# A change to a kernel

A Trainium2 kernel in raw Bass. Each change is traced through the code before it is run; then its result is given, and at the end why.

## The inputs

From the reference program:

~~~python
D_MODEL = 2048
BATCH = 1
SEQ = 256
DEPTH = 1
DEC_BATCH = 8
DEC_SEQ = 1
PAST_LEN = 2048
PAGE_SIZE = 128
N_HEADS = 8
HEAD_DIM = 64
V_DIM = 2 * HEAD_DIM
ATTN_QK_WIDTH = N_HEADS * 2 * HEAD_DIM
ATTN_V_WIDTH = N_HEADS * V_DIM
SSM_WIDTH = D_MODEL // 2
SSM_GROUP = 16
N_GROUPS = SSM_WIDTH // SSM_GROUP
STATE_DIM = 64
D_FF = 5504
CONV_W = 3
NUM_BUCKETS = 32
MAX_EXACT = NUM_BUCKETS // 2
MAX_DISTANCE = 128
Q_BLOCK = 128
LN_EPS = 1e-5
NEG_INF = -1e30
Q_END = ATTN_QK_WIDTH
K_END = 2 * ATTN_QK_WIDTH
V_END = K_END + ATTN_V_WIDTH
U_END = V_END + SSM_WIDTH
GA_END = U_END + D_MODEL
IN_WIDTH = GA_END + D_MODEL
kernel_name = 'diffattn_s5_gated_convffn_deepnorm_step'
~~~

The reference program's inputs, by name, type and shape:

~~~text
x_prompt: float32 [1, 256, 2048]
x_sample: float32 [8, 1, 2048]
cache_k: float32 [1, 160, 128, 8, 2, 64]
cache_v: float32 [1, 160, 128, 8, 128]
state_ssm_re: float32 [1, 8, 64, 64]
state_ssm_im: float32 [1, 8, 64, 64]
state_conv: float32 [1, 8, 2, 11008]
page_table: int32 [8, 16]
rel_bias: float32 [32, 8]
w_in: float32 [1, 2048, 8192]
lambda_q1: float32 [1, 64]
lambda_k1: float32 [1, 64]
lambda_q2: float32 [1, 64]
lambda_k2: float32 [1, 64]
subln_g: float32 [1, 128]
ssm_a_re: float32 [1, 64, 64]
ssm_a_im: float32 [1, 64, 64]
ssm_log_dt: float32 [1, 64]
ssm_b_re: float32 [1, 64, 64, 16]
ssm_b_im: float32 [1, 64, 64, 16]
ssm_c_re: float32 [1, 64, 16, 64]
ssm_c_im: float32 [1, 64, 16, 64]
ssm_d: float32 [1, 1024]
w_glu: float32 [1, 1024, 1024]
w_proj_attn: float32 [1, 1024, 2048]
w_proj_ssm: float32 [1, 1024, 2048]
w_out: float32 [1, 2048, 2048]
ln1_g: float32 [1, 2048]
ln1_b: float32 [1, 2048]
w_up: float32 [1, 2048, 11008]
conv_w: float32 [1, 3, 11008]
conv_b: float32 [1, 11008]
w_down: float32 [1, 5504, 2048]
ln2_g: float32 [1, 2048]
ln2_b: float32 [1, 2048]
~~~

## The kernel

This version passes the check below. Parts that the changes do not touch are left out, as marked.

~~~python
from contextlib import ExitStack
import numpy as np
import concourse.bass as bass
from concourse import mybir
ALU = mybir.AluOpType
ACT = mybir.ActivationFunctionType
AX = mybir.AxisListType
F32 = mybir.dt.float32
I32 = mybir.dt.int32
F32R = mybir.dt.float32r
P = 128
D = 2048
T = 256
B = 8
N = T + B
H = 8
HD = 64
PAGES = 16
POOL_PAGES = 160
KW = H * 2 * HD
SW = 1024
G = 64
S = 64
C = 16
PAIRS = G // 2
FF = 5504
FT = FF // P
KT = D // P
HT = SW // P
NB = 32
SLOTS = 4
# ... lines 32 to 40 left out
OH_TOEP, OH_PAGE, OH_NEW = 0, 384, 384 + PAGES * P
# ... lines 42 to 60 left out
def wait(eng, sem, value):
    if isinstance(value, int) and value <= 0:
        return
    eng.wait_ge(sem, value)
class Chain:
# ... lines 66 to 71 left out
    def wait(self, n=None):
        wait(self.eng, self.sem, self.base + (self.n if n is None else n))
# ... lines 74 to 76 left out
    def leave(self, turns):
        assert self.n == self.per, (self.n, self.per)
        self.base, self.n = self.outer + turns * self.per, 0
def build(nc, a, out, scratch):
    with ExitStack() as ctx:
        def sb(name, cols, dt=F32, rows=P):
# ... lines 83 to 85 left out
        w_in, w_glu, w_pa, w_ps, w_out, w_up, w_down = (
# ... lines 87 to 101 left out
        GATES = 2 * KT * N
# ... lines 103 to 110 left out
        gd = sb("gates", 11264)
        big = sb("big", FT * N)
        mm = sb("matrices", KT * N)
        att = sb("att", H * N)
# ... lines 115 to 117 left out
        par_rows = sb("parameter_rows", 4 * P)
# ... lines 119 to 121 left out
        q_s = sb("q_sample", H * B)
# ... lines 123 to 125 left out
        ln_rows = xf[:, 0:4 * P]
        score, prob = mm[:, KW:KW + 272], mm[:, KW + 272:KW + 544]
        multiples_i = q_s[:, 0:32].bitcast(I32)
        bank = [ctx.enter_context(nc.psum_tensor(f"bank{i}", [P, 512], F32)) for i in range(8)]
        def slot(j, kt):
            return ring[:, (j * KT + kt) * P:(j * KT + kt + 1) * P]
# ... lines 132 to 137 left out
        def xtile(k):
            return xt[:, k * N:(k + 1) * N]
        x3 = xt[:, :].rearrange("p (k n) -> p k n", n=N)
        x_rows = big[:, 0:3 * D].rearrange("p (c d) -> p c d", c=3)
        k_ring = [big[:, i * KW:(i + 1) * KW] for i in range(4)]
# ... lines 143 to 147 left out
        gate = gd[:, 0:GATES]
# ... lines 149 to 159 left out
        u_all = gcut(HT * N)
        q_t, k_t, v_t, u_t = gcut(N), gcut(N), gcut(N), gcut(N)
        s_sb, p_sb = gcut(768), gcut(768)
        p_diff, p_diff_t = gcut(384), gcut(384)
        v_rows, k_rows = gcut(256), gcut(256)
# ... lines 165 to 171 left out
        mst = bcut(512)
        ang = bcut(2048)
        MT = mm[:, 0:HT * 512].rearrange("p (t c) -> p t c", t=HT)
# ... lines 175 to 181 left out
        def sems(*names):
            return [sem(n) for n in names]
        wh_ready, wh_used, wl_ready, hn_ready = sems("weights_hi_ready", "weights_hi_used", "weights_lo_ready",
                                                     "h_unsplit_ready")
        ring_in = sems(*(f"weights_in{j}" for j in range(SLOTS)))
        k_in = sems(*(f"k_in{j}" for j in range(4)))
        v_in = sems(*(f"v_in{j}" for j in range(4)))
        xs_in, tab_in, par_in, st_in = sems("x_in", "table_in", "params_in", "state_in")
        rows_in, b_in, c_in, x0_in, page_in = sems("scan_rows_in", "b_in", "c_in", "x0_in", "pages_in")
        toep_out, toep_in = sems("toeplitz_out", "toeplitz_in")
        kv_stored, out_stored, upr_stored, y_stored = sems("kv_stored", "out_stored", "up_rows_stored", "y_stored")
        x_zero, rel_ready, const_ready, mt_zero = sems("x_rows_zeroed", "rel_ready", "constants_ready", "matrices_zeroed")
        bpad_zero, mult_ready = sems("b_padding_zeroed", "angle_multiples")
        tr, tr_used = sems("setup_transposed", "setup_copied")
        s5_tr, s5_used, s5_act, s5_dve = sems("s5_transposed", "s5_copied", "s5_act_steps", "s5_dve_steps")
        kv_zero, lam_exp = sems("kv_new_zeroed", "lambda_exp")
        pool_c, dve_c, act_c = sems("pool_chain", "dve_chain", "act_chain")
        slot_done, z_read, zv_read = sems("m_tiles_done", "m_tiles_read_by_act", "m_tiles_read_by_dve")
        kt_done, kt_read, vt_done, vt_read = sems("k_transposed", "k_rows_copied", "v_transposed", "v_rows_copied")
# ... lines 201 to 208 stand in the diff
            "diag_q_ready", "q_broadcast", "q_broadcast_copied", "kq_ready", "kq_reduced")
        smax_ready, gmax_ready, ssub_ready, sexp_ready, lsum_ready, lsum_done, spv_done, v_used, o_read = sems(
            "page_max_ready", "global_max_ready", "shifted_ready", "sample_exp_ready", "page_sum_ready",
            "denominator_ready", "sample_pv_done", "v_pages_used", "sample_out_read")
        w_ready, o_copied, ocomb_done = sems("map_weights_ready", "sample_pv_copied", "sample_out_done")
        gelu_act, gelu_dve = sems("gelu_act", "gelu_dve")
        sq_ready, ms_done, root_ready, att_ready, glu_t, ssm_ready, merged_ready, r_ready = sems(
            "squares_ready", "mean_squares", "roots_ready", "att_ready", "glu_tanh", "ssm_ready", "merged_ready",
            "residual_ready")
        mean_done, cent_ready, csq_ready, var_done, std_ready, norm_ready, h_ready = sems(
            "mean_done", "centred", "centred_squares", "var_done", "std_ready", "normalised", "h_ready")
        tap0, tap_done, th_ready, th_used, hid_ready = sems("tap0", "taps_done", "tanh_ready", "tanh_used", "hidden_ready")
        upt_done, upt_read, yt_done, yt_read = sems(
            "up_rows_transposed", "up_rows_copied", "y_transposed", "y_copied")
        block = ctx.enter_context(nc.Block())
        L1, L2 = 4 * H, 8 * H
        GLU, PROJ, OUT = L2 + HT, L2 + HT + KT, L2 + HT + 2 * KT
        UP = OUT + 2 * FT
        SPLIT_UP, SPLIT_DOWN = OUT - GLU, UP - GLU
        @block.sync
        def _(sp):
            def load_slot(n, j, *parts, split=False):
                if split:
                    sp.wait_ge(wl_ready, n - SLOTS - GLU + 1)
                else:
                    wait(sp, slot_done, n - SLOTS + 1)
                k0 = 0
                for w, rows, col in parts:
                    src = w[0:rows, bass.ds(col, P)].rearrange("(k p) m -> p k m", p=P)
                    sp.dma_start(slot3(j, k0, k0 + rows // P), src).then_inc(ring_in[j], 16)
                    k0 += rows // P
# ... lines 240 to 251 left out
            for n, name in enumerate(("ssm_c_re", "ssm_c_im")):
                rows = c_rows[:, n * 1024:(n + 1) * 1024].rearrange("p (t e s) -> p t e s", t=HT, e=2)
# ... lines 254 to 279 left out
            sp.dma_start(mm[0:NB + 1, 0:OH_COLS], a["buckets"]).then_inc(tab_in, 16)
            sp.wait_ge(rel_ready, 1)
            sp.dma_start(small[0:NB, 32:32 + H], a["rel_bias"]).then_inc(tab_in, 16)
            sp.dma_start(page_no[0:1, :], a["page_table"].rearrange("(o b) g -> o (b g)", o=1)).then_inc(page_in, 16)
            sp.dma_start(out["conv_sample"][0, :, 0, :], a["state_conv"][0, :, 1, :]).then_inc(out_stored, 16)
            load_slot(2, 2, (w_in, D, 2 * SW))
            load_slot(3, 3, (w_in, D, 3 * SW))
            sp.wait_ge(tr_used, 22)
            sp.dma_start(scratch, toep_rows[0:H, :].unsqueeze(1).to_broadcast([H, P, 384])).then_inc(toep_out, 16)
            sp.wait_ge(toep_out, 16)
            b3 = bias.rearrange("p (h x) -> p h x", h=H)
            sp.dma_start(b3[:, :, 0:256],
                         bass.AP(scratch.tensor, P - 1, [[383, P], [384 * P, H], [1, 256]])).then_inc(toep_in, 16)
# ... lines 293 to 317 stand in the diff
                    if values:
# ... lines 319 to 326 stand in the diff
            for r, name in enumerate(("ssm_re_sample", "ssm_im_sample")):
                for h in range(2):
                    sp.dma_start(out[name][h * P:(h + 1) * P, :],
# ... lines 330 to 332 left out
            load_batch(1, True, True)
            with sp.Fori(2, B) as b:
                load_batch(b, True, True)
            load_batch(B, False, True)
            with sp.Fori(0, HT // 4) as i:
                for j in range(4):
                    load_slot(L2 + 4 * i + j, j, (w_glu, SW, i * 4 * P + j * P))
            def load_proj(i, split=True):
                for j in range(4):
                    load_slot(GLU + 4 * i + j, j, (w_pa, SW, i * 4 * P + j * P), (w_ps, SW, i * 4 * P + j * P),
                              split=split)
            load_proj(0, False)
            with sp.Fori(1, KT // 4) as i:
# ... lines 346 to 353 left out
            def store_up(n, pairs):
                sp.wait_ge(upt_read, n + 1)
                for v in range(2):
                    rows = up_rows.rearrange("r (q v m) -> r v q m", q=2, v=2)[:, v, 0:pairs, :]
                    cols = bass.ds(v * FF + n * 2 * P, pairs * P)
# ... lines 359 to 381 left out
            for c in range(3):
                sp.wait_ge(yt_read, 4 * c + 4)
                rows = big[:, c * D:(c + 1) * D]
# ... lines 385 to 393 left out
        def _(pool):
# ... lines 395 to 407 left out
            pool.tensor_copy(small[:, 320:352], multiples_i[:, 0:32]).then_inc(mult_ready, 1)
            pool.memset(kv_new[:, :], 0.0).then_inc(bpad_zero, 1)
            pool.wait_ge(tr, 24)
            pool.memset(MT[:, :, 256:512], 0.0).then_inc(mt_zero, 1)
# ... lines 412 to 415 left out
            pool.wait_ge(s5_used, 10)
            ang4 = ang.rearrange("p (r q e) -> p r q e", r=2, q=PAIRS)
            def rotation(t, p):
                n = 4 * t + p
                def fine(r):
                    return ang4[:, r, bass.ds(n, 1), 0:16].to_broadcast([P, 16, 16])
                def coarse(r):
                    return ang4[:, r, bass.ds(n, 1), 16:32].rearrange("p o e -> p e o").to_broadcast([P, 16, 16])
                cos, sin = (tab[p % 2][:, r * 256:(r + 1) * 256].rearrange("p (a b) -> p a b", a=16) for r in range(2))
                t1, t2, t3, t4 = (ptmp[:, k * 256:(k + 1) * 256].rearrange("p (a b) -> p a b", a=16) for k in range(4))
                wait(pool, tab_ready, n)
                ch.did(pool.tensor_tensor(t1, coarse(0), fine(0), ALU.mult))
                ch.did(pool.tensor_tensor(t2, coarse(1), fine(1), ALU.mult))
                ch.did(pool.tensor_tensor(t3, coarse(1), fine(0), ALU.mult))
                ch.did(pool.tensor_tensor(t4, coarse(0), fine(1), ALU.mult))
                wait(pool, xs_ready, n - 1)
                ch.wait()
# ... lines 433 to 441 stand in the diff
                ch.enter(t, 1, 20)
                s5_tile(t)
            ch.leave(HT - 1)
            pool.wait_ge(c_done, 4 * HT)
            pool.wait_ge(xf_read, 4 * HT)
            def score_products(b):
                for p in range(PAGES + 1):
                    if p < PAGES:
                        pool.wait_ge(k_in[p % 4], 16 * (4 * b + p // 4 + 1))
# ... lines 451 to 453 left out
                    keys = k_ring[p % 4] if p < PAGES else k_new
                    pool.tensor_tensor(kq[p % 2], keys, q_all, ALU.mult).then_inc(kq_ready, 1)
                pool.wait_ge(smax_ready, b + 1)
                pool.partition_all_reduce(small[:, 528:544], small[:, 512:528], P,
                                          bass.bass_isa.ReduceOp.max).then_inc(gmax_ready, 1)
            for b in range(B):
                score_products(b)
            def low(m, off, k_tiles):
                pool.wait_ge(wh_ready, m + 1)
                pool.wait_ge(slot_done, GLU + m - 1)
                cols = slice((off % 2) * KT * P, (off % 2) * KT * P + k_tiles * P)
                pool.tensor_tensor(w_lo[:, cols].bitcast(F32R), slot3(off % SLOTS, 0, k_tiles).rearrange("p k m -> p (k m)"),
                                   w_hi[:, cols], ALU.subtract).then_inc(wl_ready, 1)
            with pool.Fori(0, SPLIT_DOWN // 4) as i:
# ... lines 468 to 471 left out
            with pool.Fori(0, KT // 4) as i:
# ... lines 473 to 476 left out
        def _(pe):
            def transpose(dst, src):
                k = src.shape[0]
                return pe.transpose(dst, src, ident[0:k, 0:k])
            pe.wait_ge(const_ready, 7)
            pe.wait_ge(xs_in, 32)
            for k in range(KT):
                wait(pe, tr_used, k - 3)
# ... lines 485 to 520 stand in the diff
            last.then_inc(s5_tr, 1)
            pe.wait_ge(c_in, 64)
            for k in range(4):
                wait(pe, s5_used, k - 2)
                for t in range(2):
                    for r in range(2):
                        at = r * 1024 + (2 * k + t) * P
# ... lines 528 to 533 stand in the diff
                last = transpose(bank[5][:, k * PAIRS:(k + 1) * PAIRS], yg[0:PAIRS, (9 + k) * P:(10 + k) * P])
            last.then_inc(s5_tr, 1)
            pe.wait_ge(s5_dve, 4)
            for k in range(4):
                pe.wait_ge(s5_used, 3 + k)
                for t in range(2):
                    for r in range(2):
                        at = r * 1024 + (2 * k + t) * P
# ... lines 542 to 561 stand in the diff
                pe.matmul(bank[6][:, 0:N], mst[rows, 0:P], u_t[rows, :], start=True, stop=True)
                pe.matmul(bank[7][:, 0:N], mst[rows, P:2 * P], u_t[rows, :], start=True, stop=True).then_inc(b_done, 1)
# ... lines 564 to 569 stand in the diff
                                     x_st[p % 2][:, r * N:(r + 1) * N], start=(r == 0), stop=(r == 1))
                last.then_inc(c_done, 1)
            def scores(i):
                pe.wait_ge(z_read, 4 * i + 2)
                wait(pe, pv_read, i)
                wait(pe, max_ready, i)
                for j in range(2):
                    rows = slice(64 * j, 64 * j + 64)
                    pe.matmul(bank[4 + j][:, 0:256], q_t[rows, P:2 * P], k_t[rows, 0:T], start=True, stop=True)
                    last = pe.matmul(bank[4 + j][:, 256:384], q_t[rows, 0:P], k_t[rows, 0:P], start=True, stop=True)
                last.then_inc(sc_done, 1)
            def to_rows(src, done, free, count):
                wait(pe, free, count)
# ... lines 583 to 628 stand in the diff
            for r in range(2):
                last = transpose(bank[2][0:PAIRS, r * P:(r + 1) * P], xf4[:, r, 0, :])
            last.then_inc(xft, 1)
# ... lines 632 to 638 left out
            pe.wait_ge(y_ready, HT)
            pe.wait_ge(pv_read, H)
# ... lines 641 to 645 left out
            def gate_part(b, r, c):
                if c == 0:
                    pe.wait_ge(z_read, L1 + 4 * b + r - 1)
                    pe.wait_ge(ring_in[r], 16 * (H + b + 1))
                for k in range(4 * c, 4 * c + 4):
                    last = pe.matmul(bank[r % 2][:, 0:N], slot(r, k), xtile(k), start=(k == 0), stop=(k == KT - 1))
                if c == 3:
                    last.then_inc(slot_done, 1)
# ... lines 654 to 657 left out
            def page_pv(b, p):
# ... lines 659 to 663 left out
                values = v_ring[p % 4] if p < PAGES else v_new
                for g in range(2):
                    last = pe.matmul(bank[4 + g][0:16, :], prob[:, p * 16:(p + 1) * 16], values[:, g * 512:(g + 1) * 512],
                                     start=(p == 0), stop=(p == PAGES))
                last.then_inc(v_used if p < PAGES else spv_done, 1)
# ... lines 669 to 676 left out
            def decode(b, scored, summed, more=True):
                if summed:
                    denominators(b - 1)
                for r in range(4):
# ... lines 681 to 687 stand in the diff
                if summed:
                    page_pv(b - 1, PAGES)
                    combine(b - 1)
# ... lines 691 to 693 left out
            with pe.Fori(2, B - 1) as b:
# ... lines 695 to 704 left out
            y_tiles = [yg[:, k * N:(k + 1) * N] for k in range(HT)]
            pe.wait_ge(gelu_dve, 2)
            with pe.Fori(0, 2) as i:
                for j in range(4):
                    pe.wait_ge(z_read, L2 + 4 * i + j - 1)
# ... lines 710 to 791 left out
            for c in range(3):
                for g in range(4):
                    n = 4 * c + g
                    wait(pe, yt_read, n - 3)
                    for k in range(4):
                        if c == 0:
                            pe.wait_ge(h_ready, KT + 4 * g + k + 1)
                        tile = xtile(4 * g + k)[:, c * P:min(N, (c + 1) * P)]
# ... lines 800 to 802 left out
        def _(act):
            def copy(dst, src, scale=1.0):
                return act.activation(dst, src, ACT.Copy, scale=scale)
# ... lines 806 to 812 left out
            act.wait_ge(s5_dve, 2)
            act.activation(row(6), row(10), ACT.Sin, scale=TWO_PI_DOWN).then_inc(s5_act, 1)
            act.activation(row(7), row(5), ACT.Sin, scale=-TWO_PI_DOWN, bias=small[0:PAIRS, 4:5]).then_inc(s5_act, 1)
# ... lines 816 to 827 stand in the diff
            act.wait_ge(s5_dve, 7)
            for r, src in enumerate((att[:, 1024:2048], att[:, 0:1024])):
                if r == 0:
                    act.activation(ang[:, 0:1024], src, ACT.Sin, scale=-TWO_PI_DOWN, bias=small[:, 4:5]).then_inc(s5_act, 1)
                else:
# ... lines 833 to 839 stand in the diff
                     x_st[p % 2].rearrange("p (r n) -> p r n", r=2)[:, :, T - 1:N]).then_inc(xf_read, 1)
            def exps(i):
                act.wait_ge(max_ready, i + 1)
                wait(act, pd_ready, i)
                for blk, cols in enumerate((slice(0, 256), slice(256, 384))):
                    for j in range(2):
                        k = 2 * blk + j
                        src = s_sb[:, 384 * j + cols.start:384 * j + cols.stop]
                        dst = p_sb[:, 384 * j + cols.start:384 * j + cols.stop]
# ... lines 849 to 896 stand in the diff
            copy(x0_rows[:, :], bank[5][:, :]).then_inc(xft_read, 1)
            gelu_t = mm[:, H * N:2 * H * N]
            act.wait_ge(y_ready, HT)
            act.wait_ge(mst_ready, HT)
            act.activation(gelu_t, yg[:, :], ACT.Square).then_inc(gelu_act, 1)
            act.wait_ge(gelu_dve, 1)
            act.activation(gelu_t, gelu_t, ACT.Tanh, scale=0.7978845608028654).then_inc(gelu_act, 1)
            def query(b):
                act.wait_ge(qb_done, b + 1)
                wait(act, kq_ready, 17 * b)
                copy(q_all[:, 0:512], bank[2][:, :], HD ** -0.5)
                copy(q_all[:, 512:1024], bank[3][:, :], HD ** -0.5).then_inc(qb_ready, 1)
            def copy_sums(b):
                act.wait_ge(spv_done, b + 1)
                wait(act, ocomb_done, b)
                copy(o_rows[:, 0:512], bank[4][0:16, :])
                copy(o_rows[:, 512:1024], bank[5][0:16, :]).then_inc(o_copied, 1)
# ... lines 914 to 920 stand in the diff
                    act.activation(gate[:, bass.ds((4 * b + r) * N, N)], bank[r % 2][:, 0:N], ACT.Tanh,
                                   scale=0.5).then_inc(z_read, 1)
                if summed:
# ... lines 924 to 926 left out
            query(0)
            decode(0, False)
            with act.Fori(1, B - 1) as b:
# ... lines 930 to 934 left out
            act.activation(sq, att[:, :], ACT.Square).then_inc(sq_ready, 1)
# ... lines 936 to 939 left out
            def high(g, off, branch=False, k_tiles=KT):
                g, j = g + off // SLOTS, off % SLOTS
                base = 16 * (2 * H + 2)
                act.wait_ge(ring_in[j], (g + 1) * 32 + base if branch else (g + 1) * 16 + base + 16 * 4)
                wait(act, wh_used, 4 * g + j - 1)
                wait(act, wl_ready, 4 * g + j - 1)
                act.activation(w_hi[:, (j % 2) * KT * P:(j % 2) * KT * P + k_tiles * P].bitcast(F32R),
                               slot3(j, 0, k_tiles).rearrange("p k m -> p (k m)"), ACT.Copy).then_inc(wh_ready, 1)
            for j in range(HT):
                act.wait_ge(slot_done, L2 + j + 1)
                wait(act, ssm_ready, j - 1)
                act.activation(big[:, 4352 + (j % 2) * N:4352 + (j % 2 + 1) * N], bank[j % 2][:, 0:N], ACT.Tanh,
                               scale=0.25).then_inc(z_read, 1)
                if j >= HT - 2:
                    high(0, j - HT + 2, True)
            def norm(ln):
# ... lines 956 to 961 left out
                for k in range(KT):
# ... lines 963 to 965 left out
                    act.activation(xtile(k) if ln else h_tmp[k % 4], xtile(k), ACT.Identity,
                                   scale=ln_par[:, 32 * ln + k:32 * ln + k + 1],
# ... lines 968 to 1006 left out
            first = SPLIT_DOWN // 4
# ... lines 1008 to 1017 left out
        def _(dve):
# ... lines 1019 to 1063 left out
            for k in range(4):
                dve.wait_ge(s5_tr, 2 + k)
                src = bank[4 + (1 + k) % 4][:, :].rearrange("p (t r q g c) -> p t r q g c", t=2, r=2, q=4, g=2)
                dst = MT[:, 2 * k:2 * k + 2, 256:512].rearrange("p t (r q g c) -> p t r q g c", r=2, q=4, g=2)
                for t in range(2):
                    for g in range(2):
                        rows = slice(64 * g, 64 * g + 64)
# ... lines 1071 to 1081 left out
            for r, ((x, y), op) in enumerate((((fr, fi), ALU.subtract), ((fi, fr), ALU.add))):
                ch.did(dve.tensor_tensor(w0, b_re, x, ALU.mult))
                link(dve.tensor_tensor(w1, b_im, y, ALU.mult))
                for g in range(2):
                    rows = slice(64 * g, 64 * g + 64)
                    dst = kv_new[rows, r * 1024:(r + 1) * 1024].rearrange("p (q c) -> p q c", c=2 * C)[:, :, g * C:(g + 1) * C]
# ... lines 1088 to 1119 left out
            def states(t, p):
                n = 4 * t + p
                q = bass.ds(n, 1)
                def par(k):
                    return scan_par[:, bass.ds(k * PAIRS + n, 1)]
                def old(r):
                    return x04[:, r, :, q].rearrange("p b o -> p (b o)")
                cos, sin = tab[p % 2][:, 0:256], tab[p % 2][:, 256:512]
                re, im = bank[6], bank[7]
                x_re, x_im = x_st[p % 2][:, 0:N], x_st[p % 2][:, N:2 * N]
                s_re, s_im = small[:, 400:408], small[:, 408:416]
                dve.wait_ge(tab_ready, n + 1)
                dve.wait_ge(b_done, n + 1)
                wait(dve, xs_ready, n)
                ch.did(dve.tensor_tensor(rot[0], re[:, 0:T], cos, ALU.mult))
                n1 = ch.did(dve.tensor_tensor(rot[1], im[:, 0:T], sin, ALU.mult))
                ch.did(dve.tensor_tensor(rot[2], im[:, 0:T], cos, ALU.mult))
                n2 = ch.did(dve.tensor_tensor(rot[3], re[:, 0:T], sin, ALU.mult))
                ch.did(dve.scalar_tensor_tensor(s_re, old(0), par(2), re[:, T:N], ALU.mult, ALU.add))
                dve.scalar_tensor_tensor(s_im, old(1), par(2), im[:, T:N], ALU.mult, ALU.add).then_inc(b_read, 1)
                ch.wait(n1)
                n1 = ch.did(dve.tensor_tensor(z_re, rot[0], rot[1], ALU.add))
                ch.wait(n2)
                n2 = ch.did(dve.tensor_tensor(z_im, rot[2], rot[3], ALU.subtract))
                decay = par(0).to_broadcast([P, T])
                ch.wait(n1)
                n1 = ch.did(dve.tensor_tensor_scan(y_re, decay, z_re, 0.0, ALU.mult, ALU.add))
                ch.wait(n2)
                n2 = ch.did(dve.tensor_tensor_scan(y_im, decay, z_im, 0.0, ALU.mult, ALU.add))
                wait(dve, c_done, n - 1)
                wait(dve, xf_read, n - 1)
                dve.wait_ge(b_read, n + 1)
                ch.did(dve.scalar_tensor_tensor(x_re[:, T:N], old(1), par(6), s_re, ALU.mult, ALU.add))
                ch.did(dve.scalar_tensor_tensor(x_im[:, T:N], old(0), par(3), s_im, ALU.mult, ALU.add))
                ch.wait(n1)
                ch.did(dve.tensor_tensor(rot[0], y_re, cos, ALU.mult))
                ch.did(dve.tensor_tensor(rot[2], y_re, sin, ALU.mult))
                ch.wait(n2)
                n1 = ch.did(dve.tensor_tensor(rot[1], y_im, sin, ALU.mult))
                n2 = ch.did(dve.tensor_tensor(rot[3], y_im, cos, ALU.mult))
                ch.wait(n1)
                ch.did(dve.tensor_tensor(x_re[:, 0:T], rot[0], rot[1], ALU.subtract))
                ch.wait(n2)
                dve.tensor_tensor(x_im[:, 0:T], rot[2], rot[3], ALU.add).then_inc(xs_ready, 1)
            def maxima(i):
                dve.wait_ge(sc_done, i + 1)
                wait(dve, exp_done, i)
                for j in range(2):
                    n1 = ch.did(dve.scalar_tensor_tensor(
                        s_sb[:, 384 * j:384 * (j + 1)], bank[4 + j][:, 0:384], HD ** -0.5,
                        bias3[:, bass.ds(i, 1), :].rearrange("p o x -> p (o x)"), ALU.mult, ALU.add))
                ch.wait(n1)
                s3 = s_sb.rearrange("p (j x) -> p j x", j=2)
                ch.did(dve.tensor_reduce(small[:, 420:422], s3[:, :, 0:256], AX.X, ALU.max, negate=True))
                dve.tensor_reduce(small[:, 422:424], s3[:, :, 256:384], AX.X, ALU.max, negate=True).then_inc(max_ready, 1)
            def differences(i):
                dve.wait_ge(exp_done, i + 1)
                wait(dve, pdt_done, i)
                link(dve.reciprocal(small[:, 428:432], small[:, 424:428]))
                second = small[:, 428:432].rearrange("p (k j) -> p k j", j=2)[:, :, 1]
                n1 = ch.did(dve.tensor_scalar(second, second, small[:, 25:26], None, ALU.mult))
                ch.did(dve.tensor_scalar(p_diff[:, 0:256], p_sb[:, 0:256], small[:, 428:429], None, ALU.mult))
                n2 = ch.did(dve.tensor_scalar(p_diff[:, 256:384], p_sb[:, 256:384], small[:, 430:431], None, ALU.mult))
                ch.wait(n2)
                ch.did(dve.scalar_tensor_tensor(p_diff[:, 0:256], p_sb[:, 384:640], small[:, 429:430],
                                                p_diff[:, 0:256], ALU.mult, ALU.add))
                dve.scalar_tensor_tensor(p_diff[:, 256:384], p_sb[:, 640:768], small[:, 431:432],
                                         p_diff[:, 256:384], ALU.mult, ALU.add).then_inc(pd_ready, 1)
            def y_out(t):
                dve.wait_ge(c_done, 4 * t + 4)
# ... lines 1190 to 1212 stand in the diff
            link(dve.tensor_scalar(gelu_t, gelu_t, 0.044715, 1.0, ALU.mult, ALU.add))
            dve.tensor_tensor(gelu_t, gelu_t, yg[:, :], ALU.mult).then_inc(gelu_dve, 1)
            def diag(b):
                wait(dve, qb_done, b)
                query = q_s[:, :].rearrange("p (h b) -> p h b", h=H)[:, :, bass.ds(b, 1)].to_broadcast([P, H, P])
                dve.tensor_tensor(diag_q.rearrange("p (h m) -> p h m", h=H),
                                  ident[:, :].unsqueeze(1).to_broadcast([P, H, P]), query, ALU.mult).then_inc(dq_ready, 1)
# ... lines 1220 to 1225 left out
            def sample_out(b):
                dve.wait_ge(ocomb_done, b + 1)
                dst = att[:, :].rearrange("p (h n) -> p h n", h=H)[:, :, bass.ds(T + b, 1)].rearrange("p h o -> p (h o)")
                dve.tensor_copy(dst, bank[6][:, 0:H]).then_inc(o_read, 1)
            def decode(b, summed, more=True):
                if summed:
# ... lines 1232 to 1282 left out
            for j in range(HT):
                dve.wait_ge(z_read, L2 + j + 1)
                cols = slice(j * N, (j + 1) * N)
# ... lines 1286 to 1329 left out
            for k in range(KT):
                dve.wait_ge(hn_ready, k + 1)
                cols = slice(k * N, (k + 1) * N)
# ... lines 1333 to 1378 left out
            for c in range(3):
                rows = min(P, N - c * P)
# ... lines 1381 to 1415 left out
~~~

## The check

Each version is built for the chip and then run in the instruction-level simulator with its race detector on. The run must end, and the outputs must be finite and agree with the reference within bounds. A version can fail by a data race, a semaphore race, a deadlock, NaN or inf, wrong values, a read of memory that it has not written, or a refusal by the build. The simulator fills memory that was never written with NaN and refuses most reads of bytes that still belong to an earlier tile.

## Change 1, to the kernel above

~~~diff
--- before.py
+++ after.py
@@ -201,8 +201,8 @@
         sc_done, max_ready, exp_done = sems("scores_done", "max_ready", "exp_done")
         pd_ready, pdt_done, pdt_read, pv_done, pv_read = sems(
             "p_diff_ready", "p_diff_transposed", "p_diff_copied", "pv_done", "pv_read")
-        mst_ready, tab_ready, b_done, b_read, xs_ready, c_done, xf_read, y_ready = sems(
-            "matrices_staged", "rotation_ready", "bu_done", "bu_read", "states_ready", "y_sums_done",
+        mstb_ready, mst_ready, tab_ready, b_done, b_read, xs_ready, c_done, xf_read, y_ready = sems(
+            "matrices_b_staged", "matrices_c_staged", "rotation_ready", "bu_done", "bu_read", "states_ready", "y_sums_done",
             "final_states_read", "y_ready")
         xft, xft_read = sems("final_states_transposed", "final_states_copied")
         dq_ready, qb_done, qb_ready, kq_ready, kq_read = sems(
@@ -293,25 +293,27 @@
             sp.dma_start(b3[:, :, 256:384],
                          bass.AP(scratch.tensor, 2 * P - 1, [[383, P], [384 * P, H], [1, P]])).then_inc(toep_in, 16)
             def store_head(i):
-                sp.wait_ge(kt_read, i + 1)
-                sp.wait_ge(vt_read, i + 1)
-                for rows, name in ((k_rows, "k_prompt"), (v_rows, "v_prompt")):
+                for rows, name, copied in ((k_rows, "k_prompt", kt_read), (v_rows, "v_prompt", vt_read)):
+                    sp.wait_ge(copied, i + 1)
                     sp.dma_start(out[name].rearrange("(c p) k -> p c k", p=P)[:, :, bass.ds(i * P, P)],
                                  rows.rearrange("p (c d) -> p c d", c=2)).then_inc(kv_stored, 16)
+            def load_gate(b, r):
+                load_slot(L1 + 4 * b + r, r, (w_in, D, 4 * SW + b * 4 * P + r * P))
             with sp.Fori(1, H) as i:
                 load_head(i)
                 store_head(i - 1)
+            for r in range(4):
+                load_gate(0, r)
             ck = a["cache_k"][0].rearrange("n p h j d -> n p (h j d)")
             cv = a["cache_v"][0].rearrange("n p h e -> n p (h e)")
             def load_page(cache, ring4, arrived, b, p):
                 page = sp.value_load(page_no[0:1, bass.ds(b * PAGES + p, 1)], min_val=0, max_val=POOL_PAGES - 1)
                 sp.dma_start(ring4[p % 4], cache[bass.ds(page, 1)].rearrange("o p k -> (o p) k")
                              ).then_inc(arrived[p % 4], 16)
-            def load_batch(b, keys, values):
-                for p in range(PAGES):
-                    if keys and p % 4 == 0:
-                        r = p // 4
-                        load_slot(L1 + 4 * b + r, r, (w_in, D, 4 * SW + b * 4 * P + r * P))
+            def load_batch(b, keys, values, gates=True):
+                for p in range(0 if gates or not keys else 4, PAGES):
+                    if keys and gates and p % 4 == 0:
+                        load_gate(b, p // 4)
                     if keys:
                         wait(sp, kq_ready, 17 * b + p - 3 if p >= 4 else 17 * (b - 1) + 12 + p + 1)
                         load_page(ck, k_ring, k_in, b, p)
@@ -319,8 +321,10 @@
                         wait(sp, v_used, PAGES * (b - 1) + p - 3)
                         load_page(cv, v_ring, v_in, b - 1, p)
             sp.wait_ge(page_in, 16)
-            load_batch(0, True, False)
+            for p in range(4):
+                load_page(ck, k_ring, k_in, 0, p)
             store_head(H - 1)
+            load_batch(0, True, False, gates=False)
             sp.wait_ge(xft_read, 2)
             for r, name in enumerate(("ssm_re_prompt", "ssm_im_prompt")):
                 sp.dma_start(out[name], par_rows[0:PAIRS, r * P:(r + 1) * P]).then_inc(out_stored, 16)
@@ -433,9 +437,14 @@
                 ch.did(pool.tensor_tensor(cos, t1, t2, ALU.subtract))
                 pool.tensor_tensor(sin, t3, t4, ALU.add).then_inc(tab_ready, 1)
             def s5_tile(t):
+                wait(pool, b_done, 4 * t)
+                pool.tensor_copy(mst[:, 0:256], MT[:, bass.ds(t, 1), 0:256].rearrange("p o c -> p (o c)")
+                                 ).then_inc(mstb_ready, 1)
+                rotation(t, 0)
                 wait(pool, c_done, 4 * t)
-                pool.tensor_copy(mst, MT[:, bass.ds(t, 1), :].rearrange("p o c -> p (o c)")).then_inc(mst_ready, 1)
-                for p in range(4):
+                pool.tensor_copy(mst[:, 256:512], MT[:, bass.ds(t, 1), 256:512].rearrange("p o c -> p (o c)")
+                                 ).then_inc(mst_ready, 1)
+                for p in range(1, 4):
                     rotation(t, p)
             s5_tile(0)
             with pool.Fori(1, HT) as t:
@@ -485,36 +494,50 @@
                 for c in range(3):
                     last = transpose(bank[k % 4][:, c * P:(c + 1) * P], x_rows[:, c, k * P:(k + 1) * P])
                 last.then_inc(tr, 1)
+            def m_tile(j, dst, arrived, rhs):
+                pe.wait_ge(ring_in[j], arrived)
+                k_tiles = len(rhs)
+                for k in range(k_tiles):
+                    last = pe.matmul(dst[:, 0:N], slot(j, k), rhs[k], start=(k == 0), stop=(k == k_tiles - 1))
+                last.then_inc(slot_done, 1)
+            x_tiles = [xtile(k) for k in range(KT)]
+            def z_tile(i, j):
+                wait(pe, z_read, 4 * i + j - 1)
+                m_tile(j, bank[j % 2], 16 * (i + 1), x_tiles)
+            pe.wait_ge(tr_used, KT)
+            z_tile(0, 0)
+            z_tile(0, 1)
             pe.wait_ge(par_in, 12 * 16)
-            pe.wait_ge(tr_used, 13)
             for w in range(4):
-                last = transpose(bank[0][:, w * 2 * FT:(w + 1) * 2 * FT], par_rows[0:2 * FT, w * P:(w + 1) * P])
+                last = transpose(bank[4][:, w * 2 * FT:(w + 1) * 2 * FT], par_rows[0:2 * FT, w * P:(w + 1) * P])
             last.then_inc(tr, 1)
-            pe.wait_ge(tr_used, 14)
             for w in range(4):
-                last = transpose(bank[1][:, w * KT:(w + 1) * KT], ln_rows[0:KT, w * P:(w + 1) * P])
+                last = transpose(bank[5][:, w * KT:(w + 1) * KT], ln_rows[0:KT, w * P:(w + 1) * P])
             last.then_inc(tr, 1)
             pe.wait_ge(st_in, 16)
             for g in range(3):
-                pe.wait_ge(tr_used, 15 + g)
+                if g == 2:
+                    pe.wait_ge(tr_used, KT + 1)
                 for f in range(32 * g, min(32 * g + 32, 2 * FT)):
-                    last = transpose(bank[(18 + g) % 4][:, (f % 32) * 16:(f % 32) * 16 + 16],
+                    last = transpose(bank[4 + (18 + g) % 4][:, (f % 32) * 16:(f % 32) * 16 + 16],
                                      st_rows[:, f * P:(f + 1) * P])
                 last.then_inc(tr, 1)
             pe.wait_ge(tab_in, 32)
             rel = small[0:NB + 1, 32:32 + H]
             pe.wait_ge(tr_used, 18)
-            pe.matmul(bank[1][0:H, 0:384], rel, mm[0:NB + 1, OH_TOEP:OH_TOEP + 384], start=True, stop=True).then_inc(tr, 1)
+            pe.matmul(bank[5][0:H, 0:384], rel, mm[0:NB + 1, OH_TOEP:OH_TOEP + 384], start=True, stop=True).then_inc(tr, 1)
             pe.wait_ge(tr_used, 19)
             for p in range(PAGES):
-                last = pe.matmul(bank[2][:, p * H:(p + 1) * H], mm[0:NB + 1, OH_PAGE + p * P:OH_PAGE + (p + 1) * P],
+                last = pe.matmul(bank[6][:, p * H:(p + 1) * H], mm[0:NB + 1, OH_PAGE + p * P:OH_PAGE + (p + 1) * P],
                                  rel, start=True, stop=True)
             last.then_inc(tr, 1)
             pe.wait_ge(tr_used, 20)
             for b in range(B):
-                last = pe.matmul(bank[3][:, b * H:(b + 1) * H], mm[0:NB + 1, OH_NEW + b * P:OH_NEW + (b + 1) * P],
+                last = pe.matmul(bank[7][:, b * H:(b + 1) * H], mm[0:NB + 1, OH_NEW + b * P:OH_NEW + (b + 1) * P],
                                  rel, start=True, stop=True)
             last.then_inc(tr, 1)
+            z_tile(0, 2)
+            pe.wait_ge(tr_used, 24)
             pe.wait_ge(x0_in, 64)
             for k in range(4):
                 last = transpose(bank[4][:, k * P:(k + 1) * P], x0_rows[:, k * P:(k + 1) * P])
@@ -528,6 +551,7 @@
                         last = transpose(bank[4 + (1 + k) % 4][:, (2 * t + r) * P:(2 * t + r + 1) * P],
                                          c_rows[:, at:at + P])
                 last.then_inc(s5_tr, 1)
+            z_tile(0, 3)
             pe.wait_ge(s5_dve, 3)
             pe.wait_ge(s5_used, 2)
             for k in range(7):
@@ -542,20 +566,8 @@
                         last = transpose(bank[4 + (6 + k) % 4][:, (2 * t + r) * P:(2 * t + r + 1) * P],
                                          kv_new[:, at:at + P])
                 last.then_inc(s5_tr, 1)
-            def m_tile(j, dst, arrived, rhs):
-                pe.wait_ge(ring_in[j], arrived)
-                k_tiles = len(rhs)
-                for k in range(k_tiles):
-                    last = pe.matmul(dst[:, 0:N], slot(j, k), rhs[k], start=(k == 0), stop=(k == k_tiles - 1))
-                last.then_inc(slot_done, 1)
-            x_tiles = [xtile(k) for k in range(KT)]
-            pe.wait_ge(tr_used, 24)
-            pe.wait_ge(s5_used, 10)
-            def z_tile(i, j):
-                wait(pe, z_read, 4 * i + j - 1)
-                m_tile(j, bank[j % 2], 16 * (i + 1), x_tiles)
             def bu(t, p):
-                pe.wait_ge(mst_ready, t + 1)
+                pe.wait_ge(mstb_ready, t + 1)
                 pe.wait_ge(z_read, 4 * t + 4)
                 wait(pe, b_read, 4 * t + p)
                 rows = slice(32 * p, 32 * p + 32)
@@ -564,6 +576,7 @@
             def cx(t, p):
                 pe.wait_ge(xs_ready, 4 * t + p + 1)
                 if p == 0:
+                    pe.wait_ge(mst_ready, t + 1)
                     wait(pe, y_ready, t)
                 for r in range(2):
                     last = pe.matmul(bank[3][32 * p:32 * p + 32, 0:N], mst[:, (2 + r) * P + 32 * p:(2 + r) * P + 32 * p + 32],
@@ -583,46 +596,46 @@
                 transpose(bank[2][:, 0:P], src[:, 0:P])
                 transpose(bank[2][:, P:2 * P], src[:, P:2 * P])
                 transpose(bank[2][0:B, 2 * P:3 * P], src[:, T:N]).then_inc(done, 1)
-            def prompt_pv(i):
+            def keys_to_rows(i):
+                to_rows(k_t, kt_done, pdt_read, i)
+            def values_to_rows(i):
+                pe.wait_ge(z_read, 4 * i + 3)
+                to_rows(v_t, vt_done, kt_read, i + 1)
+            def p_diff_rows(i):
                 pe.wait_ge(pd_ready, i + 1)
                 pe.wait_ge(vt_read, i + 1)
                 for k, at in enumerate((256, 0, P)):
                     last = transpose(bank[2][:, k * P:(k + 1) * P], p_diff[:, at:at + P])
                 last.then_inc(pdt_done, 1)
+            def prompt_pv(i):
                 pe.wait_ge(pdt_read, i + 1)
                 pe.matmul(bank[4][:, 0:T], v_rows[:, 0:P], p_diff_t[:, 0:T], start=True, stop=False)
                 pe.matmul(bank[4][:, P:T], v_rows[:, P:2 * P], p_diff_t[:, T:T + P], start=False, stop=True).then_inc(pv_done, 1)
-            def head(i, s5):
+            def head(i, first=False, last=False):
                 t = i - 1
                 z_tile(i, 0)
-                if s5:
-                    bu(t, 0)
-                z_tile(i, 1)
-                if s5:
-                    cx(t, 0)
-                    bu(t, 1)
-                z_tile(i, 2)
-                scores(i)
-                if s5:
-                    cx(t, 1)
-                    bu(t, 2)
-                z_tile(i, 3)
-                to_rows(k_t, kt_done, pdt_read, i)
-                pe.wait_ge(z_read, 4 * i + 3)
-                to_rows(v_t, vt_done, kt_read, i + 1)
-                if s5:
-                    cx(t, 2)
-                    bu(t, 3)
-                prompt_pv(i)
-                if s5:
-                    cx(t, 3)
-            head(0, False)
-            head(1, True)
+                if not first:
+                    cx(t - 1, 3)
+                values_to_rows(i - 1)
+                bu(t, 0)
+                for j in range(1, 4):
+                    z_tile(i, j)
+                    if j == 3:
+                        p_diff_rows(i - 1)
+                    cx(t, j - 1)
+                    bu(t, j)
+                prompt_pv(i - 1)
+                if not last:
+                    keys_to_rows(i)
+                    scores(i)
+            pe.wait_ge(s5_used, 10)
+            keys_to_rows(0)
+            scores(0)
+            head(1, first=True)
             with pe.Fori(2, H) as i:
-                head(i, True)
-            for p in range(4):
-                bu(HT - 1, p)
-                cx(HT - 1, p)
+                head(i)
+            head(H, last=True)
+            cx(HT - 1, 3)
             pe.wait_ge(xf_read, 4 * HT)
             pe.wait_ge(pdt_read, H)
             xf4 = xf[:, :].rearrange("p (r c q) -> p r c q", r=2, c=9)
@@ -681,7 +694,7 @@
                     if scored and more and r == 3:
                         broadcast_q(b + 1)
                     for c in range(4):
-                        if scored:
+                        if scored and summed:
                             gate_part(b, r, c)
                         if summed:
                             page_pv(b - 1, 4 * r + c)
@@ -816,12 +829,36 @@
             for k in range(KT):
                 act.wait_ge(tr, k + 1)
                 copy(xtile(k), bank[k % 4][:, 0:N]).then_inc(tr_used, 1)
+            q_s3 = q_s[:, :].rearrange("p (h b) -> p h b", h=H)
+            def copy_q(i):
+                act.wait_ge(slot_done, 4 * i + 1)
+                wait(act, sc_done, i)
+                copy(q_t, bank[0][:, 0:N])
+                copy(q_s3[:, bass.ds(i, 1), :].rearrange("p o b -> p (o b)"), bank[0][:, T:N]).then_inc(z_read, 1)
+            def copy_k(i):
+                act.wait_ge(slot_done, 4 * i + 2)
+                wait(act, kt_done, i)
+                copy(k_t, bank[1][:, 0:N]).then_inc(z_read, 1)
+            def copy_v(i):
+                act.wait_ge(slot_done, 4 * i + 3)
+                wait(act, vt_done, i)
+                copy(v_t, bank[0][:, 0:N]).then_inc(z_read, 1)
+            def copy_u(i):
+                act.wait_ge(slot_done, 4 * i + 4)
+                wait(act, b_done, 4 * i)
+                copy(u_t, bank[1][:, 0:N])
+                copy(u_all[:, bass.ds(i * N, N)], bank[1][:, 0:N]).then_inc(z_read, 1)
             for n, (dst, rows, cols) in enumerate((
                     (conv_par[:, :], P, 8 * FT), (ln_par[:, :], P, 4 * KT), (conv_state[:, 0:512], P, 512),
                     (conv_state[:, 512:1024], P, 512), (conv_state[:, 1024:2 * FT * 16], P, 2 * FT * 16 - 1024),
                     (toep_rows[0:H, :], H, 384), (bias_pg[:, :], P, PAGES * H), (bias_nw[:, :], P, B * H))):
                 act.wait_ge(tr, KT + n + 1)
-                copy(dst, bank[n % 4][0:rows, 0:cols]).then_inc(tr_used, 1)
+                copy(dst, bank[4 + n % 4][0:rows, 0:cols]).then_inc(tr_used, 1)
+                if n == 4:
+                    copy_q(0)
+                    copy_k(0)
+            copy_v(0)
+            copy_u(0)
             act.wait_ge(par_in, 12 * 16)
             act.wait_ge(s5_dve, 6)
             act.activation(small[:, 28:30], small[:, 26:28], ACT.Exp).then_inc(lam_exp, 1)
@@ -833,7 +870,6 @@
                     act.activation(ang[:, 1024:2048], src, ACT.Sin, scale=TWO_PI_DOWN).then_inc(s5_act, 1)
             act.wait_ge(kv_zero, 1)
             xf4 = xf[:, :].rearrange("p (r c q) -> p r c q", r=2, c=9)
-            q_s3 = q_s[:, :].rearrange("p (h b) -> p h b", h=H)
             def final_states(t, p):
                 act.wait_ge(xs_ready, 4 * t + p + 1)
                 copy(xf4[:, :, :, bass.ds(4 * t + p, 1)].rearrange("p r c o -> p r (c o)"),
@@ -849,48 +885,45 @@
                         last = act.activation(dst, src, ACT.Exp, bias=small[:, 420 + k:421 + k],
                                               accum_out=small[:, 424 + k:425 + k])
                 last.then_inc(exp_done, 1)
-            def head(i, s5):
-                t = i - 1
-                act.wait_ge(slot_done, 4 * i + 1)
-                wait(act, sc_done, i)
-                copy(q_t, bank[0][:, 0:N])
-                copy(q_s3[:, bass.ds(i, 1), :].rearrange("p o b -> p (o b)"), bank[0][:, T:N]).then_inc(z_read, 1)
-                act.wait_ge(slot_done, 4 * i + 2)
-                wait(act, kt_done, i)
-                copy(k_t, bank[1][:, 0:N]).then_inc(z_read, 1)
-                if s5:
-                    final_states(t, 0)
-                act.wait_ge(slot_done, 4 * i + 3)
-                wait(act, vt_done, i)
-                copy(v_t, bank[0][:, 0:N]).then_inc(z_read, 1)
-                if s5:
-                    final_states(t, 1)
+            def first_gate(r):
+                act.wait_ge(slot_done, L1 + r + 1)
+                act.activation(gate[:, r * N:(r + 1) * N], bank[r % 2][:, 0:N], ACT.Tanh, scale=0.5).then_inc(z_read, 1)
+            def key_rows(i):
                 act.wait_ge(kt_done, i + 1)
                 wait(act, kv_stored, 32 * i)
                 copy(k_rows, bank[2][:, 0:256])
                 copy(k_new[0:B, bass.ds(i * P, P)], bank[2][0:B, 256:384]).then_inc(kt_read, 1)
+            def value_rows(i):
                 act.wait_ge(vt_done, i + 1)
                 wait(act, pv_done, i)
+                act.wait_ge(kv_stored, 32 * i + 16)
                 copy(v_rows, bank[2][:, 0:256])
                 copy(v_new[0:B, bass.ds(i * P, P)], bank[2][0:B, 256:384]).then_inc(vt_read, 1)
-                exps(i)
-                if s5:
-                    final_states(t, 2)
-                act.wait_ge(slot_done, 4 * i + 4)
-                wait(act, b_done, 4 * i)
-                copy(u_t, bank[1][:, 0:N])
-                copy(u_all[:, bass.ds(i * N, N)], bank[1][:, 0:N]).then_inc(z_read, 1)
-                act.wait_ge(pdt_done, i + 1)
+            def head(i, first=False, last=False):
+                t = i - 1
+                first_gate(0) if last else copy_q(i)
+                if not first:
+                    final_states(t - 1, 3)
+                value_rows(i - 1)
+                first_gate(1) if last else copy_k(i)
+                final_states(t, 0)
+                exps(i - 1)
+                first_gate(2) if last else copy_v(i)
+                final_states(t, 1)
+                act.wait_ge(pdt_done, i)
                 copy(p_diff_t, bank[2][:, 0:384]).then_inc(pdt_read, 1)
-                act.wait_ge(pv_done, i + 1)
-                copy(att[:, bass.ds(i * N, T)], bank[4][:, 0:T]).then_inc(pv_read, 1)
-                if s5:
-                    final_states(t, 3)
-            head(0, False)
-            with act.Fori(1, H) as i:
-                head(i, True)
-            for p in range(4):
-                final_states(HT - 1, p)
+                final_states(t, 2)
+                first_gate(3) if last else copy_u(i)
+                act.wait_ge(pv_done, i)
+                copy(att[:, bass.ds((i - 1) * N, T)], bank[4][:, 0:T]).then_inc(pv_read, 1)
+                if not last:
+                    key_rows(i)
+            key_rows(0)
+            head(1, first=True)
+            with act.Fori(2, H) as i:
+                head(i)
+            head(H, last=True)
+            final_states(HT - 1, 3)
             act.wait_ge(xft, 1)
             copy(par_rows[0:PAIRS, 0:2 * P], bank[2][0:PAIRS, 0:2 * P]).then_inc(xft_read, 1)
             act.wait_ge(xft, 2)
@@ -914,7 +947,8 @@
             def decode(b, summed=True, more=True):
                 if not summed:
                     act.wait_ge(kv_stored, 32 * H)
-                for r in range(4):
+                    query(1)
+                for r in range(4 if summed else 0):
                     if r == 3 and more:
                         query(b + 1)
                     act.wait_ge(slot_done, L1 + 4 * b + r + 1)
@@ -1190,23 +1224,22 @@
                 dve.scalar_tensor_tensor(yg[:, bass.ds(t * N, N)], u_all[:, bass.ds(t * N, N)],
                                          small[:, bass.ds(16 + t, 1)], bank[3][:, 0:N], ALU.mult, ALU.add
                                          ).then_inc(y_ready, 1)
-            def head(i):
-                states(i - 1, 0)
-                states(i - 1, 1)
-                maxima(i)
-                states(i - 1, 2)
-                differences(i)
-                states(i - 1, 3)
-                y_out(i - 1)
-            maxima(0)
-            differences(0)
-            head(1)
-            with dve.Fori(2, H) as i:
+            def head(i, first=False):
+                t = i - 1
+                if not first:
+                    states(t - 1, 3)
+                    y_out(t - 1)
+                states(t, 0)
+                maxima(i - 1)
+                states(t, 1)
+                differences(i - 1)
+                states(t, 2)
+            head(1, first=True)
+            with dve.Fori(2, H + 1) as i:
                 ch.enter(i, 2, 4 * 16 + 3 + 5)
                 head(i)
-            ch.leave(H - 2)
-            for p in range(4):
-                states(HT - 1, p)
+            ch.leave(H - 1)
+            states(HT - 1, 3)
             y_out(HT - 1)
             gelu_t = mm[:, H * N:2 * H * N]
             dve.wait_ge(gelu_act, 1)
~~~

### Trace

1. Hunks in order.
- Semaphores: `mstb_ready` is added.
- SP: `store_head` waits `kt_read` and `vt_read` separately. The four gate tiles of batch 0 load right after the head loop. Pages 0 to 3 load before `store_head(H - 1)`.
- Pool: `mst` is copied in halves, with `rotation(t, 0)` between them.
- PE setup: `z_tile(0, 0..3)` is interleaved with the setup transposes, which move to banks 4-7.
- PE heads: software-pipelined by one, and `head(H)` computes the first gates. `decode(0)` skips `gate_part`.
- ACT: `copy_q(0)` and `copy_k(0)` follow setup copy n=4; `copy_v(0)` and `copy_u(0)` follow n=7. Heads are re-ordered; `first_gate` is new.
- DVE: states, maxima and differences are re-ordered; trip counts change.

2. Setup banks. Groups n=0..7 use banks 4,5,6,7,4,5,6,7. The reuses at n=4,5,6,7 wait `tr_used` 17,18,19,20, which are the copies of n=0,1,2,3. `x0` in bank 4 waits `tr_used` 24. `z_tile(0,0)` and `(0,1)` use banks 0 and 1 after `tr_used` 16, when all x copies are done and every `xtile` is written. `z_tile(0,2)` waits `z_read` 1 and `(0,3)` waits 2. The banks are clean.

3. Setup progress. Could ACT block in `copy_q(0)` while PE needs it? `slot_done` 1 and 2 come from matmuls issued before any parameter transpose. PE needs `tr_used` 20 at most before its last `tr` increment, and 21 is reached before `copy_q(0)`. `copy_v(0)` needs `slot_done` 3, issued after `tr` 24. `copy_u(0)` needs `z_tile(0,3)`, behind `s5_used` 1, whose producer is left out. No printed cycle appears.

4. Pipelined heads, i=1. `keys_to_rows(0)` has `k_t`, because `z_tile(0,3)` waited `z_read` 2. `scores(0)` follows. In `head(1)`, `z_tile(1,0)` waits 3, then `values_to_rows(0)` waits `kt_read` 1. ACT `value_rows(0)` waits `kv_stored` 16: SP issues that store after `load_head(1)`, which needs only `slot_done` 4. It arrives.

5. Middle trip, i=4, t=3.
- `z_tile(4,0)`, `cx(2,3)`, `values_to_rows(3)` and `bu(3,0)` go out. DVE runs `states(2,3)`, `y_out(2)`, `states(3,0)`, `maxima(3)`, `states(3,1)`, `differences(3)`, `states(3,2)`.
- `p_diff_rows(3)` needs `pd_ready` 4, behind `states(3,1)`, whose `bu(3,1)` was issued at j=1.
- `copy_u(4)` needs `b_done` 16, from `bu(3,3)`, which needs `b_read` 15 from `states(3,2)`. No cycle.
- `k_t` is now also read by `scores` after its transpose, so `kt_done` alone does not protect it; ACT's earlier `wait(act, sc_done, i)` in `copy_q` does.
- Bank 2 passes keys, values, p_diff through `kt_read`, `vt_read`, `pdt_read`. Bank 4 is guarded by `pv_read`.

6. Last trip, i=8. Gate loads n=32..35 wait `slot_done` 29..32. `z_tile(8,0)` waits `ring_in[0]` 144, the ninth load. `z_read` then ends at 36, and `gate_part(1,0)` expects 35 or more. `value_rows(7)` waits `kv_stored` 240: `store_head(7)` now precedes the `kq_ready` waits, so it is reachable.

7. Counts. `states` makes 16 chain steps, `maxima` 3, `differences` 5, so 72 per trip stands. `Fori(2, 9)` has 7 trips and `ch.leave(H - 1)` is 7. Pool keeps 20 per trip.

8. `mst` halves. The B half waits `b_done` 4t and the C half `c_done` 4t. `bu` waits `mstb_ready`, `cx(t,0)` waits `mst_ready`. `rotation(t,0)` runs before the `c_done` wait and needs `xs_ready` 4t-1; `states(t-1,3)` has its table already. It closes.

9. First gates write `gate[:, 0:1056]`. If `gcut` starts at column 0 (its definition is left out) and `bias` is its first cut, these are `bias` columns of heads 0 to 2, read by `maxima(0..2)`. PE's `cx(6,0)` waited `y_ready` 6 before `z_tile(8,0)`, so those reads are ordered first.

10. Early copies into shared bytes. `q_t` and `k_t` lie in the `gcut` cuts, which may share bytes with `st_rows` (definition left out). ACT's n=4 copy waits `tr` 21, after the last state transpose, so that reader is covered.

11. Does the second write of `copy_q(0)` share bytes? It writes `q_s3[:, bass.ds(i, 1), :]`, which for i=0 is `q_s` columns 0 to 7. But `multiples_i = q_s[:, 0:32].bitcast(I32)`, and Pool reads it in `pool.tensor_copy(small[:, 320:352], multiples_i[:, 0:32]).then_inc(mult_ready, 1)`. The same eight columns are read by Pool and now overwritten by ACT during setup.

12. What orders that read before the write? ACT's printed waits before `copy_q(0)` are `s5_dve` 2, `tr` up to 21 and `slot_done` 1. PE reaches those through `const_ready`, `xs_in`, `tr_used`, `par_in`, `st_in` and `ring_in`. Pool signals the copy with `mult_ready`, then `bpad_zero`, then waits `tr` 24 before `mt_zero`. None of these three is on the printed path to `tr` 21 or `slot_done` 1. The Trainium skill's overview says engines run independently and synchronize only through semaphores, so Pool's early position proves nothing.

13. Could `s5_dve` 2 carry it? That step precedes the sines of `row(10)` and `row(5)`; the 32 multiples would serve the `[P, 1024]` angles behind `s5_dve` 7. DVE's wait on `mult_ready` is left out, so an early one cannot be excluded. Before the change `copy_q(0)` stood behind `act.wait_ge(s5_dve, 7)` and `act.wait_ge(kv_zero, 1)`. The move takes it ahead of both.

14. Weighing. Pipeline, banks and counts hold. The one unclosed place is `q_s` columns 0 to 7: Pool's read of the multiples against ACT's early query write, with no printed semaphore between them. The numbers would likely come out right, since Pool reads early, but a race detector needs an order. The forecast is a data race there, tempered by the unseen DVE lines.

Verdict before the run: it fails with a data race (chance of passing: 40 in 100).

### Result

The version failed with a data race.

~~~text
RaceCondition: Single-core race (core 0)
WRITE(q_sample) without proper synchronization with prior op READ(q_sample) which is Pool instruction #18, but this WRITE is only synchronized with Pool instructions through #15.
Prior Instruction I-2271 :  PL TensorCopy wait:S[pool_chain]>=3 out=[dt.float32@small_set+320:[[592, 128], [1, 32]]] in=[dt.int32@q_sample_set:[[64, 128], [1, 32]]]  update:S[angle_multiples]++1
Current Instruction I-8705 : ACT Activation out=[dt.float32@q_sample_set:[[64, 128], [1, 8]]] in=[dt.float32@bank0_set+256:[[512, 128], [1, 8]], 0, 1, 0] func=ActivationFunctionType.Copy  update:S[m_tiles_read_by_act]++1
~~~

## Trying a fix

Steps 11 and 12 found this. The READ of `q_sample` is Pool's #18, the `multiples_i` copy raising `angle_multiples`; the eight-column WRITE is `copy_q(0)`, ordered only through Pool #15. The moved call lacks a wait on `mult_ready`; copies 1 to 7 follow in ACT's queue.

~~~diff
--- before.py
+++ after.py
@@ -856,4 +856,5 @@
                 copy(dst, bank[4 + n % 4][0:rows, 0:cols]).then_inc(tr_used, 1)
                 if n == 4:
+                    act.wait_ge(mult_ready, 1)
                     copy_q(0)
                     copy_k(0)
~~~

`mult_ready` rises when Pool's reading copy completes, so the wait orders the query write after it. Pool raises it before its wait for `tr` 24, so ACT holding back `tr_used` 22 should close no cycle, unless a left-out Pool wait does. No count or space total changes. The main risk is a second race of the early `q_t`, `k_t`, `v_t` or `u_t` writes with setup data in left-out cuts; a pass is more likely than not. Chance of passing: 69 in 100.

The patched version passed the check.

The pass confirms that the one wait closes the race, and no second fault showed in the simulator; the patched version was not run on a chip. The patch cures the fault and keeps the early head-0 copies. It orders a little more than the race needs: the `q_t` copy, `copy_k(0)` and the later setup copies also stand behind Pool's copy, though only the `q_s3` write needs it. The wait could stand between the two copies of `copy_q`, which would free only the `q_t` copy; that form was not run.

## Why change 1 failed

The message's rule decides: a write needs a semaphore path from the earlier read of the same bytes on another engine. In the passing kernel the same copy stood after `act.wait_ge(s5_dve, 7)` and `act.wait_ge(kv_zero, 1)`; likely one of these followed Pool's read, but their producers are left out.

The Trainium skill's overview calls unsynced access by independent engines a real hazard. Whether ACT would overtake Pool on a chip is not run.

The trace in hindsight. The forecast was right. Steps 11 and 12 decided it: the alias of `multiples_i` with `q_s` columns 0 to 7, then the search for an order. Step 13 left open an early DVE wait on `mult_ready`; the result settles that no such order reaches this write. Steps 3, 4, 9, 10 and 13 rested partly on left-out lines. The patched version's pass settles, for the simulator, the doubts of steps 3, 9 and 10. Step 14's "The numbers would likely come out right" stays not run.

To carry over. When a buffer's first write is moved earlier in an engine's stream, list every alias of its bytes, including setup scratch made by `bitcast`, and find the chain of semaphore waits by which each earlier reader or writer on another engine is known to be finished.
